# A change to a kernel

A Trainium2 kernel in Tile. Each change is traced through the code before it is run; then its result is given, and at the end why.

## The reference

~~~python
import math
import jax, jax.numpy as jnp
from jax import lax
import numpy as np
D_MODEL = 1024
BATCH = 1
SEQ = 1024
DEPTH = 1
CHUNK = 64
D_MIX = D_MODEL
GM_GROUPS = 8
GM_GROUP_DIM = 64
GM_WIDTH = GM_GROUPS * GM_GROUP_DIM
GM_BLOCK = 128
DN_HEADS = 4
DN_HEAD_DIM = 128
DN_WIDTH = DN_HEADS * DN_HEAD_DIM
DN_CONV = 4
D_IN = 2 * GM_WIDTH + 4 * DN_WIDTH + 2 * DN_HEADS
D_FF = 2816
EPS = 1e-6
kernel_name = "hybrid_gmlp_gated_deltanet_macaron"
def rmsnorm(x, g):
    xf = x.astype(jnp.float32)
    y = xf * lax.rsqrt(jnp.mean(xf * xf, axis=-1, keepdims=True) + EPS)
    return (y * g.astype(jnp.float32)).astype(x.dtype)
def layernorm(x, g, b):
    xf = x.astype(jnp.float32)
    mu = jnp.mean(xf, axis=-1, keepdims=True)
    var = jnp.mean(jnp.square(xf - mu), axis=-1, keepdims=True)
    y = (xf - mu) * lax.rsqrt(var + EPS)
    return (y * g.astype(jnp.float32) + b.astype(jnp.float32)).astype(x.dtype)
def l2norm(x):
    return x * lax.rsqrt(jnp.sum(x * x, axis=-1, keepdims=True) + EPS)
def swiglu(x, w_gate, w_up, w_down):
    return (jax.nn.silu(x @ w_gate) * (x @ w_up)) @ w_down
def chunk_causal_mask(n):
    c = jnp.arange(n) // CHUNK
    return c[None, :] <= c[:, None]
def spatial_gating(u, v, w_s, b_s, ln_g, ln_b):
    B, T, _ = v.shape
    v = layernorm(v, ln_g, ln_b)
    nb = T // GM_BLOCK
    vb = v.reshape(B, nb, GM_BLOCK, GM_GROUPS, GM_GROUP_DIM)
    w = jnp.where(chunk_causal_mask(GM_BLOCK)[None], w_s, 0.0).astype(v.dtype)
    mixed = jnp.einsum('gij,bnjgc->bnigc', w, vb) + b_s.T[:, :, None].astype(v.dtype)
    return u * mixed.reshape(B, T, GM_WIDTH)
def causal_dwconv(x, w):
    K, C = w.shape
    return lax.conv_general_dilated(
        x, w[:, None, :].astype(x.dtype), window_strides=(1,), padding=[(K - 1, 0)],
        dimension_numbers=('NWC', 'WIO', 'NWC'), feature_group_count=C)
def gated_delta_rule(q, k, v, beta, g):
    B, T, H, Dk = q.shape
    Dv = v.shape[-1]
    C = CHUNK
    N = T // C
    scale = Dk ** -0.5
    def to_chunks(t):
        return t.reshape(B, N, C, H, *t.shape[3:]).swapaxes(2, 3)
    q, k, v = to_chunks(q * scale), to_chunks(k), to_chunks(v)
    beta, g = to_chunks(beta), to_chunks(g)
    g = jnp.cumsum(g, axis=-1)
    tri = jnp.tril(jnp.ones((C, C), bool))
    strict = jnp.tril(jnp.ones((C, C), bool), -1)
    decay = jnp.exp(jnp.where(tri, g[..., :, None] - g[..., None, :], -jnp.inf))
    k_beta = k * beta[..., None]
    v_beta = v * beta[..., None]
    L = jnp.where(strict, jnp.einsum('bnhid,bnhjd->bnhij', k_beta, k) * decay, 0.0)
    eye = jnp.eye(C, dtype=L.dtype)
    rhs = jnp.concatenate([v_beta, k_beta * jnp.exp(g)[..., None]], axis=-1)
    sol = lax.linalg.triangular_solve(L + eye, rhs, left_side=True, lower=True,
                                      unit_diagonal=True)
    u_c, w_c = sol[..., :Dv], sol[..., Dv:]
    attn = jnp.where(tri, jnp.einsum('bnhid,bnhjd->bnhij', q, k) * decay, 0.0)
    g_last = g[..., -1]
    k_dec = k * jnp.exp(g_last[..., None] - g)[..., None]
    q_dec = q * jnp.exp(g)[..., None]
    xs = tuple(jnp.moveaxis(t, 1, 0) for t in (q_dec, k_dec, u_c, w_c, attn, g_last))
    def step(S, inp):
        qd, kd, uc, wc, a, gl = inp
        v_new = uc - jnp.einsum('bhcd,bhde->bhce', wc, S)
        o = jnp.einsum('bhcd,bhde->bhce', qd, S) + jnp.einsum('bhij,bhje->bhie', a, v_new)
        S = S * jnp.exp(gl)[..., None, None] + jnp.einsum('bhcd,bhce->bhde', kd, v_new)
        return S, o
    S0 = jnp.zeros((B, H, Dk, Dv), q.dtype)
    _, o = lax.scan(step, S0, xs)
    return jnp.moveaxis(o, 0, 1).swapaxes(2, 3).reshape(B, T, H, Dv)
def setup_inputs(seed: int = 0) -> dict:
    key = jax.random.key(seed)
    ks = jax.random.split(key, 24)
    f32 = jnp.float32
    L = DEPTH
    def nrm(k, shape, scale):
        return jax.random.normal(k, shape, f32) * scale
    def gain(k, shape):
        return 1.0 + 0.05 * jax.random.normal(k, shape, f32)
    dt = jnp.exp(jax.random.uniform(ks[13], (L, DN_HEADS), f32, math.log(1e-3), math.log(1e-1)))
    return {
        "x": jax.random.normal(ks[0], (BATCH, SEQ, D_MODEL), f32),
        "ffn1_norm": gain(ks[1], (L, D_MODEL)),
        "ffn1_w_gate": nrm(ks[2], (L, D_MODEL, D_FF), D_MODEL ** -0.5),
        "ffn1_w_up": nrm(ks[3], (L, D_MODEL, D_FF), D_MODEL ** -0.5),
        "ffn1_w_down": nrm(ks[4], (L, D_FF, D_MODEL), D_FF ** -0.5),
        "mix_norm": gain(ks[5], (L, D_MODEL)),
        "w_in": nrm(ks[6], (L, D_MODEL, D_IN), D_MODEL ** -0.5),
        "gm_ln_g": gain(ks[7], (L, GM_WIDTH)),
        "gm_ln_b": nrm(ks[8], (L, GM_WIDTH), 0.02),
        "gm_w_s": nrm(ks[9], (L, GM_GROUPS, GM_BLOCK, GM_BLOCK), GM_BLOCK ** -0.5),
        "gm_b_s": 1.0 + nrm(ks[10], (L, GM_GROUPS, GM_BLOCK), 0.1),
        "dn_conv_w": nrm(ks[11], (L, DN_CONV, 3 * DN_WIDTH), DN_CONV ** -0.5),
        "dn_a_log": jnp.log(jax.random.uniform(ks[12], (L, DN_HEADS), f32, 1.0, 16.0)),
        "dn_dt_bias": dt + jnp.log(-jnp.expm1(-dt)),
        "dn_norm": gain(ks[14], (L, DN_HEAD_DIM)),
        "w_out": nrm(ks[15], (L, D_MIX, D_MODEL), D_MIX ** -0.5),
        "ffn2_norm": gain(ks[16], (L, D_MODEL)),
        "ffn2_w_gate": nrm(ks[17], (L, D_MODEL, D_FF), D_MODEL ** -0.5),
        "ffn2_w_up": nrm(ks[18], (L, D_MODEL, D_FF), D_MODEL ** -0.5),
        "ffn2_w_down": nrm(ks[19], (L, D_FF, D_MODEL), D_FF ** -0.5),
        "final_norm": gain(ks[20], (D_MODEL,)),
    }
def reference(x, ffn1_norm, ffn1_w_gate, ffn1_w_up, ffn1_w_down, mix_norm, w_in,
              gm_ln_g, gm_ln_b, gm_w_s, gm_b_s, dn_conv_w, dn_a_log, dn_dt_bias, dn_norm,
              w_out, ffn2_norm, ffn2_w_gate, ffn2_w_up, ffn2_w_down, final_norm):
    B, T, _ = x.shape
    split_at = [GM_WIDTH, 2 * GM_WIDTH, 2 * GM_WIDTH + 3 * DN_WIDTH,
                2 * GM_WIDTH + 4 * DN_WIDTH, 2 * GM_WIDTH + 4 * DN_WIDTH + DN_HEADS]
    for l in range(DEPTH):
        x = x + 0.5 * swiglu(rmsnorm(x, ffn1_norm[l]), ffn1_w_gate[l], ffn1_w_up[l], ffn1_w_down[l])
        h = rmsnorm(x, mix_norm[l])
        p = h @ w_in[l]
        u_a, v_a, qkv, z, b_raw, a_raw = jnp.split(p, split_at, axis=-1)
        y_a = spatial_gating(jax.nn.gelu(u_a), jax.nn.gelu(v_a), gm_w_s[l], gm_b_s[l],
                             gm_ln_g[l], gm_ln_b[l])
        qkv = jax.nn.silu(causal_dwconv(qkv, dn_conv_w[l])).astype(jnp.float32)
        q, k, v = jnp.split(qkv, 3, axis=-1)
        q = l2norm(q.reshape(B, T, DN_HEADS, DN_HEAD_DIM))
        k = l2norm(k.reshape(B, T, DN_HEADS, DN_HEAD_DIM))
        v = v.reshape(B, T, DN_HEADS, DN_HEAD_DIM)
        beta = jax.nn.sigmoid(b_raw.astype(jnp.float32))
        g = -jnp.exp(dn_a_log[l].astype(jnp.float32)) * jax.nn.softplus(
            a_raw.astype(jnp.float32) + dn_dt_bias[l].astype(jnp.float32))
        o = gated_delta_rule(q, k, v, beta, g)
        zg = jax.nn.silu(z.astype(jnp.float32)).reshape(B, T, DN_HEADS, DN_HEAD_DIM)
        y_b = (rmsnorm(o, dn_norm[l]) * zg).reshape(B, T, DN_WIDTH).astype(x.dtype)
        x = x + jnp.concatenate([y_a, y_b], axis=-1) @ w_out[l]
        x = x + 0.5 * swiglu(rmsnorm(x, ffn2_norm[l]), ffn2_w_gate[l], ffn2_w_up[l], ffn2_w_down[l])
    return rmsnorm(x, final_norm)
_drawn_inputs = setup_inputs
def setup_inputs(seed=0):
    import zlib
    import numpy as np
    out = dict(_drawn_inputs(seed))
    spreads = {}
    factors = {'gm_ln_g': 3.557, 'gm_ln_b': 8.0, 'dn_norm': 3.428, 'ffn2_norm': 3.485}
    for name, (base, spread) in spreads.items():
        noise = np.random.default_rng([zlib.crc32(name.encode()), seed]).standard_normal(out[name].shape)
        drawn = base * np.exp(spread * noise) if base else spread * noise
        out[name] = __import__('jax').numpy.asarray(drawn.astype(out[name].dtype))
    for name, factor in factors.items():
        out[name] = (out[name] * factor).astype(out[name].dtype)
    return out
~~~

## The kernel

This version passes the check below. Parts that the changes do not touch are left out, as marked.

~~~python
# ... lines 1 to 4 stand in the diff
from concourse import mybir
from concourse._compat import with_exitstack
F32 = mybir.dt.float32
F32R = mybir.dt.float32r
AF = mybir.ActivationFunctionType
ALU = mybir.AluOpType
PSUM = bass.MemoryType.PSUM
DRAM = bass.MemoryType.DRAM
P = 128
T = 1024
D = 1024
KC = 8
NCH = 22
HEADS = 4
EPS = 1e-6
C_ID, C_TRI, C_TSW, C_REM, C_E, C_O, C_ML, C_MA = range(8)
NCONST = 8
@with_exitstack
def block_kernel(ctx: ExitStack, tc, a, out):
    nc = tc.nc
    def pool(stack, name, bufs=1, space=None):
        kw = {} if space is None else {"space": space}
        return stack.enter_context(tc.tile_pool(name=name, bufs=bufs, reuse_waits="tile", **kw))
    cp = pool(ctx, "cp")
    xp = pool(ctx, "xp", 8)
# ... lines 30 to 37 left out
    def mm(*args, **kw):
        nc.tensor.matmul(*args, **kw)
    def mm3(o, lh, ll, rh, rl, first, last, **kw):
        mm(o, lh, rh, start=first, stop=False, **kw)
        mm(o, lh, rl, start=False, stop=False, **kw)
        mm(o, ll, rh, start=False, stop=last, **kw)
    def split(h, l, src):
        nc.scalar.copy(h, src)
        nc.vector.tensor_tensor(l, src, h, op=ALU.subtract)
    def grow(name):
        g = cp.tile([P, D], F32, tag="grow", name="grow")
        nc.scalar.dma_start(g, a[name].to_broadcast([P, D]))
# ... lines 50 to 52 left out
    def rstd_of(src, junk, n):
        ms = sm.tile([P, 1], F32, tag="ms", name="ms", bufs=4)
        nc.scalar.activation(junk, src, AF.Square, accum_out=ms)
        rs = sm.tile([P, 1], F32, tag="rs", name="rs", bufs=4)
        nc.vector.tensor_scalar(rs, ms, 1.0 / n, EPS, op0=ALU.mult, op1=ALU.add)
        rpow(rs, rs, 1)
        return rs
    def normed(xt, g, xn, junk=None):
        rs = rstd_of(xt, xn if junk is None else junk, D)
        nc.vector.scalar_tensor_tensor(xn, xt, rs, g, op0=ALU.mult, op1=ALU.mult)
        return xn
    def act_tile(p=ap, tag="actT", name="actT", dt=F32R, **kw):
        return p.tile([P, 2, 4, 512], dt, tag=tag, name=name, **kw)
    def acts():
        return [[act_tile() for _ in range(2)] for _ in range(2)]
    def transposed(pp, blk):
        ps = bank(*pp)
        for i in range(4):
            nc.tensor.transpose(ps[:, i * P:(i + 1) * P], blk(i), ident)
        return ps.rearrange("p (c n) -> p c n", c=4)
    def to_T(pp, blk, tt, dst):
        sl = slice(tt * P, tt * P + P)
        for q in range(2):
            pv = transposed(pp, lambda i: blk(q * 4 + i))
# ... lines 77 to 122 stand in the diff
            self.put("B22", i, b22, nc.vector)
# ... lines 124 to 133 stand in the diff
        hd = [dr.tile([2, P, T], F32, tag=f"hd{i}", name=f"hd{i}") for i in range(NCH // 2)]
        def gtile(dt, name):
            return gp.tile([P, 2, 512], dt, tag="gsp", name=name, bufs=7)
        def load_gu(c):
            raw = []
            for j in range(2):
                r = gp.tile([P, 2, 512], F32, tag="graw", name="graw", bufs=2)
                nc.sync.dma_start(r, wgu[c][:, j * 1024:(j + 1) * 1024].rearrange("p (s n) -> p s n", s=2))
                raw.append(r)
            a11, a12, a21, a22 = raw[0][:, 0], raw[0][:, 1], raw[1][:, 0], raw[1][:, 1]
            def comb(n, u, v, op):
                f = gp.tile([P, 512], F32, tag="sf", name=n, bufs=3)
                nc.gpsimd.tensor_tensor(f, u, v, op=op)
                return f
            def sp(n, src):
                t = gtile(F32R, "g" + n)
                split(t[:, 0], t[:, 1], src)
                return t.rearrange("p s (k n) -> p s k n", k=4)
            g = {}
            s1 = comb("s1", a21, a22, ALU.add)
            g["B11"] = sp("a11", a11)
            s2 = comb("s2", s1, a11, ALU.subtract)
            g["T2"] = sp("s2", s2)
            g["T1"] = sp("s1", s1)
            s3 = comb("s3", a11, a21, ALU.subtract)
            g["T3"] = sp("s3", s3)
            g["B21"] = sp("a12", a12)
            s4 = comb("s4", a12, s2, ALU.subtract)
            g["B22"] = sp("s4", s4)
            g["T4"] = sp("a22", a22)
            gu_s[c] = g
        def gu(c, pp, sl=slice(0, 512)):
            g = gu_s[c]
            w = sl.stop - sl.start
            pa, pb, pc, pd = (bank(*pp)[:, :w] for _ in range(4))
            def prod(p, n, first, last):
                wt, x = g[n], B[n]
# ... lines 171 to 178 stand in the diff
            prod(pb, "T2", True, True)
            nc.vector.tensor_tensor(p1, pb, p1, op=ALU.add)
            prod(pc, "T1", True, False)
            nc.vector.tensor_tensor(e, pc, p1, op=ALU.add)
            prod(pd, "T3", True, False)
            nc.vector.tensor_tensor(up[:, 1], pd, e, op=ALU.add)
            prod(pa, "B21", False, True)
            nc.scalar.activation(sg[:, 0], pa, AF.Silu)
            prod(pc, "B22", False, True)
            nc.vector.tensor_tensor(sg[:, 1], pc, p1, op=ALU.add)
            nc.scalar.activation(sg[:, 1], sg[:, 1], AF.Silu)
            nc.vector.tensor_tensor(sg[:, 1], sg[:, 1], up[:, 1], op=ALU.mult)
            prod(pd, "T4", False, True)
            nc.vector.tensor_tensor(up[:, 0], pd, p1, op=ALU.add)
            nc.vector.tensor_tensor(sg[:, 0], sg[:, 0], up[:, 0], op=ALU.mult)
# ... lines 194 to 209 stand in the diff
        def load_x(x, pairs, th, dh):
            for i, q in enumerate(pairs):
                ks = slice(2 * i, 2 * i + 2)
                nc.sync.dma_start(x[:, 0, ks], hd[q][:, :, th * 512:th * 512 + 512].rearrange("j p n -> p j n"))
                nc.sync.dma_start(x[:, 1, ks], wd[2 * q:2 * q + 2][:, :, dh * 512:dh * 512 + 512].rearrange("j p n -> p j n"))
        def unit(l, r):
            u = bp.tile([P, 2, 2, 2, 512], F32R, tag="cmb", name="unit", bufs=3)
            for i, s in enumerate((l, r)):
                split(u[:, 0, i], u[:, 1, i], s)
            return u
        def group(p0, m, first, last):
            n = 2 * m
            if m == 1:
                ts = [ap.tile([P, 2, 2, 2, 512], F32, tag="actT", name="hx") for _ in range(2)]
                x1, x2, x3, x4 = ts[0][:, 0], ts[1][:, 1], ts[0][:, 1], ts[1][:, 0]
            else:
# ... lines 226 to 242 stand in the diff
                    tsl = slice(t * P, t * P + P)
                    for j in range(2):
                        mm3(ps[t], u[:, 0, 0, j, tsl], u[:, 1, 0, j, tsl], u[:, 0, 1, j], u[:, 1, 1, j],
                            first and j == 0, last and j == 1, skip_group_check=True)
                    if evac is not None:
                        evac(t, ps[t])
            def to_x(t, f):
                def ev(i, p):
                    xv = xts[t + i][:, f * 512:f * 512 + 512]
                    nc.vector.scalar_tensor_tensor(xv, p, 0.5, xv, op0=ALU.mult, op1=ALU.add)
                return ev
            def to_acc(i, p):
# ... lines 255 to 282 stand in the diff
            ]
            ps = None
            for f, pp, start, stop, ev in plan:
                for kp in range(m):
                    def prep(f=f, kp=kp):
                        return f(kp, slice(2 * kp, 2 * kp + 2))
                    def run(u, pp=pp, kp=kp, start=start, stop=stop, ev=ev):
                        nonlocal ps
                        if start and kp == 0:
                            ps = [bank(*pp) for _ in range(4)]
                        mms(ps, u, start and kp == 0, stop and kp == m - 1, ev if kp == m - 1 else None)
                    yield prep, run
        def pair(q):
            raw = ap.tile([P, 2, 2, T], F32, tag="actT", name="hx")
            nc.sync.dma_start(raw[:, 0], hd[q].rearrange("j p n -> p j n"))
            nc.sync.dma_start(raw[:, 1], wd[2 * q:2 * q + 2].rearrange("j p n -> p j n"))
            def prep(i):
                t = bp.tile([P, 2, 2, T], F32R, tag="cmb", name="unit", bufs=3)
                for j in range(2):
                    split(t[:, 0, j], t[:, 1, j], raw[:, i, j])
                return t
            return prep
        units = chain(group(0, 1, True, False), group(2, 2, False, False), group(6, 2, False, True))
        ahead = []
        for prep, run in units:
            ahead.append((run, prep()))
            if len(ahead) > 2:
                r, u = ahead.pop(0)
                r(u)
        prep = pair(10)
        r, u = ahead.pop(0)
        r(u)
        w = [prep(0)]
        r, u = ahead.pop(0)
# ... lines 317 to 322 stand in the diff
                fs = slice(f * 512, f * 512 + 512)
                p = bank(*X)
                for j in range(2):
# ... lines 326 to 332 stand in the diff
    odram = out.rearrange("o (t p) d -> o t p d", p=P)[0]
    xd = dr.tile([8, P, D], F32, tag="xd", name="xd")
    def load_x(src, ts):
        xs = {}
        for t in ts:
            xs[t] = xp.tile([P, D], F32, tag="x", name="x")
            nc.sync.dma_start(xs[t], src[t])
        return xs
    nc.scalar.dma_start(ident, a["cst"][:, 0:P])
    xs = load_x(xdram, (0, 4))
    g = grow("ffn1_norm")
    xs.update(load_x(xdram, (1, 5, 2, 6, 3, 7)))
    bgd = [dr.tile([P, BL], F32, tag=f"bg{i}", name=f"bg{i}") for i in range(2)]
    with ExitStack() as f1:
        ps = psums(f1, (4, 4))
# ... lines 348 to 364 stand in the diff
                st["hT"] = acts()
# ... lines 366 to 374 stand in the diff
        ps_m, ps_a, ps_s = psums(mid, (3, 3, 2))
        wp = pool(mid, "wp")
        ep = pool(mid, "ep")
        ts = pool(mid, "ts")
        up = pool(mid, "up")
        tl = pool(mid, "tl")
        lv = pool(mid, "lv")
        kp = pool(mid, "kp")
        yblk = middle(tc, nc, a, locals())
    with ExitStack() as f2:
        ps = psums(f2, (4, 4))
# ... lines 386 to 392 stand in the diff
                to_T((ps[1], "ax"), lambda c: yblk(t, c), j, yT[i])
        xs = load_x(xd, chain(*order))
        def w_out(i):
            for ch in range(4):
                ws = []
                for s in range(2):
                    raw = gp.tile([P, 2, 512], F32, tag="graw", name="graw", bufs=2)
                    nc.sync.dma_start(raw, a["wo"][ch][s].rearrange("p (q n) -> p q n", q=2))
                    for q in range(2):
                        w = gp.tile([P, 2, 512], F32R, tag="gsp", name="wo", bufs=7)
                        split(w[:, 0], w[:, 1], raw[:, q])
                        ws.append(w.rearrange("p s (k n) -> p s k n", k=2))
                for j, t in enumerate(order[i]):
                    tsl = slice(j * P, j * P + P)
                    p = bank(ps[0], "mm")[:, :256]
                    for k in range(KC):
                        w, y = ws[k // 2], yT[i][k // 4]
# ... lines 410 to 431 stand in the diff
def diag(d):
    return d[:, :32 * P].rearrange("b (r n) -> b r n", n=P)[:, :, :32]
def middle(tc, nc, a, L):
    ts, up, lv, kp, wp, xp, dr, sm, ep, late = (L[n] for n in ("ts", "up", "lv", "kp", "wp", "xp", "dr", "sm", "ep", "tl"))
    ps_m, ps_a, ps_s = L["ps_m"], L["ps_a"], L["ps_s"]
    bgd = L["bgd"]
    hT, ident = L["hT"], L["ident"]
    bank, mm, mm3, split, rpow = L["bank"], L["mm"], L["mm3"], L["split"], L["rpow"]
    csa = kp.tile([P, NCONST - 1, P], F32, tag="kst", name="csa", bufs=3)
    nc.scalar.dma_start(csa, a["cst"][:, P:].rearrange("p (c n) -> p c n", n=P))
    def K(i):
        return csa[:, i - 1]
    def rows(name, w):
        t = ts.tile([P, w], F32, tag=name, name=name)
        nc.scalar.dma_start(t, a[name].to_broadcast([P, w]))
# ... lines 447 to 452 left out
    def load_w(src):
        raw = wp.tile([P, src.shape[-1]], F32, tag="raw", name="raw", bufs=2)
        nc.sync.dma_start(raw, src)
        s = wp.tile([P, 2, src.shape[-1]], F32R, tag="wk", name="wk", bufs=4)
        split(s[:, 0], s[:, 1], raw)
        return s
    def token_major(srcs, n, evac, act, tiles=range(8)):
        for _ in token_steps(srcs, n, evac, act, tiles):
            pass
    def token_steps(srcs, n, evac, act, tiles=range(8)):
        ws = [load_w(s).rearrange("p s (k n) -> p s k n", k=4) for s in srcs]
        for t in tiles:
            h = act[t // 4]
            tsl = slice((t % 4) * P, (t % 4) * P + P)
            ps = bank(ps_m, "mm")
# ... lines 468 to 471 left out
            yield
    sp = {n: dr.tile([8, P, 512], F32, tag="sp" + n, name="sp" + n) for n in "zvm"}
    def spill(n, ch, func=None):
        def f(t, ps):
            e = ep.tile([P, 256], F32, tag="ev", name="ev", bufs=2)
            if func is None:
                nc.vector.tensor_copy(e, ps[:, :256])
            else:
                nc.scalar.activation(e, ps[:, :256], func)
            nc.sync.dma_start(sp[n][t][:, ch * 256:ch * 256 + 256], e)
# ... lines 482 to 486 left out
    token_major([a["wz0"][0], a["wz0"][1]], 264, ev_z0, hT)
# ... lines 488 to 496 left out
    nc.vector.tensor_tensor(hv(xa), av, dtb.unsqueeze(2).to_broadcast([P, HEADS, 8]), op=ALU.add)
# ... lines 498 to 504 left out
    nc.vector.tensor_tensor(xa, xa, na, op=ALU.add)
    nc.vector.tensor_scalar(xa, xa, -1.0, None, op0=ALU.mult)
    nc.vector.tensor_tensor(hv(xa), hv(xa), alog.unsqueeze(2).to_broadcast([P, HEADS, 8]), op=ALU.mult)
    psg = bank(ps_a, "ax")
    for i, c in enumerate((C_TRI, C_TSW, C_REM, C_E, C_O)):
        mm(psg[:, i * 32:(i + 1) * 32], K(c), xa, start=True, stop=True)
# ... lines 511 to 514 left out
    psr = bank(ps_a, "ax")
# ... lines 516 to 521 left out
    def decay(h):
        el = xp.tile([P, 2, 512], F32, tag="x", name="EL")
        ea = xp.tile([P, 2, 512], F32, tag="x", name="EA")
        for hf in range(2):
            r0 = h * 8 + hf * 4
            grb = lv.tile([P, 512], F32, tag="VT", name="grb", bufs=2)
            nc.sync.dma_start(grb, grd[:, r0 * P:(r0 + 4) * P].to_broadcast([P, 512]))
            lv_, av_ = v4(el[:, hf]), v4(ea[:, hf])
            nc.gpsimd.tensor_tensor(lv_, K(C_ML).unsqueeze(1).to_broadcast([P, 4, P]), v4(grb), op=ALU.subtract)
            nc.gpsimd.tensor_tensor(lv_, lv_, b4(gc[:, r0:r0 + 4]), op=ALU.add)
            nc.scalar.activation(lv_, lv_, AF.Exp)
            for t in range(4):
                nc.vector.scalar_tensor_tensor(av_[:, t], grb[:, tl(t)], gc[:, r0 + t:r0 + t + 1], K(C_MA), op0=ALU.subtract, op1=ALU.add)
# ... lines 535 to 537 left out
    for i in range(2):
        z = late.tile([P, 512], F32, tag=f"L32{i}", name=f"L32{i}")
        nc.gpsimd.memset(z, 0.0)
        L32z.append(z)
# ... lines 542 to 547 left out
    def tl(t):
        return slice(t * P, (t + 1) * P)
    def big(name, bufs=1):
        p = {"VT": lv, "rv": lv, "aT": lv, "u": up}.get(name, late)
        return p.tile([P, 512], F32, tag=name, name=name, bufs=bufs)
    def small(name):
        return sm.tile([P, 4], F32, tag=name, name=name)
    def four(lf, rf, pp=(ps_a, "ax")):
        ps = bank(*pp)
        for t in range(4):
            mm(ps[:, tl(t)], lf(t), rf(t), start=True, stop=True)
        return ps
    def fourT(f):
        ps = bank(ps_a, "ax")
# ... lines 562 to 564 left out
    def proj_conv(blk, dsts):
        w = load_w(a["wqkv"][blk]).rearrange("p s (k n) -> p s k n", k=KC)
        prev = None
        for half in range(2):
            h = hT[half]
            ps = bank(ps_m, "mm")
            for k in range(KC):
                mm3(ps, w[:, 0, k], w[:, 1, k], h[k // 4][:, 0, k % 4], h[k // 4][:, 1, k % 4], k == 0, k == KC - 1)
            pad = ts.tile([P, 515], F32, tag="pad", name="pad", bufs=2)
# ... lines 574 to 578 left out
            nc.scalar.copy(pad[:, 3:515], ps)
            acc = ep.tile([P, 512], F32, tag="acc", name="acc", bufs=2)
            nc.vector.tensor_scalar(acc, pad[:, 0:512], cw[:, blk, 0:1], None, op0=ALU.mult)
            for j in range(1, 4):
                nc.vector.scalar_tensor_tensor(acc, pad[:, j:j + 512], cw[:, blk, j:j + 1], acc, op0=ALU.mult, op1=ALU.add)
            d = dsts[half]
            nc.scalar.activation(d, acc if len(d.shape) == 2 else v4(acc), AF.Silu)
    def sumsq_pow(junk, src, scale, add, name):
        ss = small("ss" + name)
        for t in range(4):
            nc.scalar.activation(junk(t), src(t), AF.Square, accum_out=ss[:, t:t + 1])
        r = small("r" + name)
        nc.vector.tensor_scalar(r, ss, scale, add, op0=ALU.mult, op1=ALU.add)
        rpow(r, r, 4)
        return r
    def keys(h, fill):
        kst = [kp.tile([P, 3, 512], F32, tag="kst", name="kst", bufs=3) for _ in range(2)]
# ... lines 596 to 599 left out
        for _ in range(4):
            next(fill, None)
        for hf in range(2):
            KT, kd, rw = (kst[hf][:, i] for i in range(3))
            cs = slice(h * 8 + hf * 4, h * 8 + hf * 4 + 4)
# ... lines 605 to 618 left out
    def substitute():
        Lb = late.tile([P, 32, 32], F32, tag="XS", name="Lb", bufs=2)
        nc.sync.dma_start(Lb, diag(Ld))
        X = kp.tile([P, 32, 32], F32, tag="kst", name="X", bufs=3)
        nc.scalar.dma_start(X, a["i32"].to_broadcast([P, 1024]).rearrange("p (r c) -> p r c", r=32))
        tb = big("vn", 2)
        for j in range(31):
            n, w = 31 - j, j + 1
            tv = tb[:, :n * w].rearrange("p (n w) -> p n w", w=w)
            nc.vector.tensor_tensor(tv, Lb[:, j + 1:, j:j + 1].to_broadcast([P, n, w]),
                                    X[:, j:j + 1, :w].to_broadcast([P, n, w]), op=ALU.mult)
            nc.vector.tensor_tensor(X[:, j + 1:, :w], X[:, j + 1:, :w], tv, op=ALU.subtract)
        nc.sync.dma_start(diag(bgd[0]), X)
        Z = late.tile([P, 32, 32], F32, tag="XS", name="Zb", bufs=2)
        nc.vector.tensor_copy(Z, X.rearrange("p r c -> p c r"))
        nc.sync.dma_start(diag(bgd[1]), Z)
    def head(h):
        U, WQ, KS, AT, RQ = [], [], [], [], []
        ZZ = []
        for hf in range(2):
            u = h * 2 + hf
            ks = kp.tile([P, 3, 512], F32, tag="kst", name="ks", bufs=3)
            nc.sync.dma_start(ks, kst_d[u].rearrange("p (a n) -> p a n", a=3))
            KS.append(ks)
            XS = late.tile([P, 2, 512], F32, tag="XS", name="XS", bufs=2)
# ... lines 644 to 646 left out
            for c in range(2):
                r = slice(c * 64 + 32, c * 64 + 64)
                q = slice(c * 64, c * 64 + 32)
                nc.sync.dma_start(v4(L32)[r, :, q], full(Ld, u)[r, :, q])
            X32, Z = XS[:, 0], XS[:, 1]
            pp = four(lambda t: L32[:, tl(t)], lambda t: Z[:, tl(t)])
            Pm = big("rv", 2)
            nc.scalar.copy(Pm, pp)
            qp = four(lambda t: X32[:, tl(t)], lambda t: Pm[:, tl(t)])
            nc.vector.tensor_tensor(Z, Z, qp, op=ALU.subtract)
            wq = xp.tile([P, 4, 256], F32, tag="x", name="wq")
            WQ.append(wq)
            wps = four(lambda t: ks[:, 2, tl(t)], lambda t: Z[:, tl(t)])
            wv = wps.rearrange("p (t c n) -> p t c n", t=4, c=2)
            nc.scalar.copy(wq[:, :, 0:64], wv[:, :, 0])
            nc.vector.tensor_copy(wq[:, :, 192:256], wv[:, :, 1])
            ZZ.append(Z)
        VT = [big("VT", 2) for _ in range(2)]
        proj_conv(8 + h, VT)
        proj_conv(h, [w[:, :, 64:192] for w in WQ])
        for hf in range(2):
            cs = slice(h * 8 + hf * 4, h * 8 + hf * 4 + 4)
# ... lines 669 to 671 left out
            up = four(lambda t: ZZ[hf][:, tl(t)], lambda t: rv[:, tl(t)])
            u = big("u", 2)
            nc.scalar.copy(u, up)
            wq, ks = WQ[hf], KS[hf]
            qps = fourT(lambda t: wq[:, t, 64:192])
            rq = sumsq_pow(lambda t: qps[:, tl(t)], lambda t: qps[:, tl(t)], P, P * EPS, "q")
            aps = four(lambda t: ks[:, 0, tl(t)], lambda t: wq[:, t, 64:192])
# ... lines 679 to 684 left out
            if hf == 0:
                oh = xp.tile([P, 8, P], F32, tag="x", name="oh")
                o_h[h] = oh
                S = late.tile([P, P], F32, tag="S", name="S", bufs=2)
                nc.gpsimd.memset(S, 0.0)
            kd = ks[:, 1]
            vn = big("vn", 2)
            ov = oh[:, hf * 4:hf * 4 + 4]
            for t in range(4):
                col = h * 8 + hf * 4 + t
                for c in range(2):
                    me = slice(c * 64, c * 64 + 64)
                    ot = slice(64 - c * 64, 128 - c * 64)
                    ps = bank(ps_s, "sc")
                    mm(ps[:, :P], wq[:, t, c * P:(c + 1) * P], S, start=True, stop=True)
                    nc.vector.tensor_tensor(vn[me, tl(t)], u[me, tl(t)], ps[me, :P], op=ALU.subtract)
                    nc.scalar.activation(ov[me, t], ps[ot, :P], AF.Copy, scale=ex[ot, 1, col:col + 1])
                    ds = bank(ps_s, "sc")
                    mm(ds[:, :P], kd[me, tl(t)], vn[me, tl(t)], start=True, stop=True)
                    Sn = late.tile([P, P], F32, tag="S", name="S", bufs=2)
                    nc.vector.scalar_tensor_tensor(Sn, S, ex[:, 3 + c, col:col + 1], ds[:, :P], op0=ALU.mult, op1=ALU.add)
                    S = Sn
            avp = four(lambda t: aT[:, tl(t)], lambda t: vn[:, tl(t)])
            nc.vector.tensor_tensor(ov, v4(avp), ov, op=ALU.add)
# ... lines 709 to 712 left out
            nc.vector.tensor_scalar(ro, sso, 1.0 / P, EPS, op0=ALU.mult, op1=ALU.add)
# ... lines 714 to 720 left out
    def tm(name, ch, ev):
        w = a[f"w{name}"][ch]
        token_major([w[0], w[1]], 256, ev, hT)
    def gm_consts():
# ... lines 725 to 727 left out
        bs = late.tile([P, 8], F32, tag="bs", name="bs")
        nc.scalar.dma_start(bs, a["gmb"])
        wsT = []
        for i in range(2):
# ... lines 732 to 734 left out
            wsT.append(w)
        return lng, lnb, bs, wsT
    def mix(t, v, gm):
        lng, lnb, bs, wsT = gm
        st = sm.tile([P, 6], F32, tag="bst", name="bst")
        nc.vector.bn_stats(st, v)
        mv = sm.tile([P, 2], F32, tag="bmv", name="bmv")
        nc.vector.bn_aggr(mv, st)
        rs = sm.tile([P, 1], F32, tag="brs", name="brs")
        nc.vector.tensor_scalar(rs, mv[:, 1:2], EPS, None, op0=ALU.add)
        rpow(rs, rs, 1)
        nc.vector.scalar_tensor_tensor(v, v, mv[:, 0:1], lng, op0=ALU.subtract, op1=ALU.mult)
        nc.vector.scalar_tensor_tensor(v, v, rs, lnb, op0=ALU.mult, op1=ALU.add)
    Vt = {}
    def ev_v(gm):
        def f(t, ps):
            if t % 2 == 0:
                Vt[t // 2] = kp.tile([P, 2, 512], F32, tag="kst", name="vm", bufs=3)
                nc.sync.dma_start(Vt[t // 2][:, :, 0:256], sp["v"][t:t + 2, :, 0:256].rearrange("t p n -> p t n"))
            Vs = Vt[t // 2]
            nc.scalar.activation(Vs[:, t % 2, 256:512], ps[:, :256], GELU)
            mix(t, Vs[:, t % 2], gm)
            if t % 2 == 1:
                for gh in range(2):
                    mp = bank(ps_a, "ax")
                    for g in range(4):
                        gg = gh * 4 + g
                        mm(mp[:, tl(g)], gm[3][gh][:, g], Vs[:, :, gg * 64:gg * 64 + 64], start=True, stop=True)
                    nc.vector.tensor_tensor(
                        Vs[:, :, gh * 256:gh * 256 + 256].rearrange("p t (g c) -> p g t c", g=4),
                        mp.rearrange("p (g t c) -> p g t c", g=4, t=2),
                        gm[2][:, gh * 4:gh * 4 + 4].unsqueeze(2).unsqueeze(3).to_broadcast([P, 4, 2, 64]), op=ALU.add)
                nc.sync.dma_start(sp["m"][t - 1:t + 1].rearrange("t p n -> p t n"), Vs)
        return f
    def ev_u(ch):
        def f(t, ps):
            e = ep.tile([P, 256], F32, tag="ev", name="ev", bufs=2)
            nc.scalar.activation(e, ps[:, :256], GELU)
            m = ep.tile([P, 256], F32, tag="acc", name="m", bufs=2)
            d = sp["m"][t][:, ch * 256:ch * 256 + 256]
            nc.sync.dma_start(m, d)
            nc.gpsimd.tensor_tensor(m, m, e, op=ALU.mult)
            nc.sync.dma_start(d, m)
        return f
    def steps(name, ch, ev):
        w = a[f"w{name}"][ch]
        return token_steps([w[0], w[1]], 256, ev, hT)
    fill = chain(token_steps([a["wz1"][0], a["wz1"][1]], 256, spill("z", 1), hT), steps("v", 0, spill("v", 0, GELU)))
# ... lines 783 to 793 left out
    for t in range(0, 8, 2):
        y = xp.tile([P, 2, 512], F32, tag="x", name="ya")
        nc.sync.dma_start(y, sp["m"][t:t + 2].rearrange("t p n -> p t n"))
        ya.append(y)
# ... lines 798 to 817 left out
def _layout(np, x, ffn1_norm, ffn1_w_gate, ffn1_w_up, ffn1_w_down, mix_norm, w_in, gm_ln_g, gm_ln_b, gm_w_s,
# ... lines 819 to 829 left out
    m = dict(
        x=x, ffn1_norm=ffn1_norm, mix_norm=mix_norm, ffn2_norm=ffn2_norm, final_norm=final_norm.reshape(1, D),
        f1gu=gu(ffn1_w_gate, ffn1_w_up), f1wd=ffn1_w_down.reshape(NCH, P, D),
        f2gu=gu(ffn2_w_gate, ffn2_w_up), f2wd=ffn2_w_down.reshape(NCH, P, D),
# ... lines 834 to 845 left out
def kernel(**inputs):
    import numpy as _np
    import concourse.bacc as _bacc
    import concourse.tile as _tile
    from concourse.bass_utils import run_bass_kernel_spmd as _run
# ... lines 851 to 853 left out
    for name, arr in laid.items():
        arrays[f"in_{name}_dram"] = arr
        args[name] = nc.dram_tensor(f"in_{name}_dram", arr.shape, mybir.dt.from_np(arr.dtype), kind="ExternalInput").ap()
# ... lines 857 to 862 left out
~~~

## The check

Each version is built for the chip and then run in the instruction-level simulator with its race detector on. The run must end, and the outputs must be finite and agree with the reference within bounds. A version can fail by a data race, a semaphore race, a deadlock, NaN or inf, wrong values, a read of memory that it has not written, or a refusal by the build. The simulator fills memory that was never written with NaN and refuses most reads of bytes that still belong to an earlier tile. Tile gives a tile its slot at its first write; tiles of one tag take their slots in the order in which the code first writes them, while other ready work may be reordered; a deadlock over slots is found when the kernel is built.

## Change 1, to the kernel above

~~~diff
--- before.py
+++ after.py
@@ -1,4 +1,5 @@
-from itertools import chain
+from functools import partial
+from itertools import chain, zip_longest
 from contextlib import ExitStack
 import concourse.bass as bass
 import concourse.tile as tile
@@ -77,46 +78,50 @@
             nc.scalar.copy(dst[q][:, 0, :, sl], pv)
             nc.vector.tensor_tensor(dst[q][:, 1, :, sl], pv, dst[q][:, 0, :, sl], op=ALU.subtract)
     class Combos:
-        def __init__(self, xts, g, qp, bp, pp):
-            self.xts, self.g, self.qp, self.bp, self.pp, self.B, self.f = xts, g, qp, bp, pp, {}, {}
-        def tile(self, n):
+        def __init__(self, g, qp, bp):
+            self.g, self.qp, self.bp, self.B, self.f = g, qp, bp, {}, {}
+        def put(self, n, i, src, eng):
             if n not in self.B:
                 if n in ("T1", "T3", "B21"):
                     self.B[n] = act_tile(self.bp, "cmb", n, bufs=3)
                 else:
                     self.B[n] = act_tile(name=n)
-            return self.B[n]
-        def put(self, n, i, src, eng):
-            t = self.tile(n)
-            sl = slice(i * P, i * P + P)
-            nc.scalar.copy(t[:, 0, :, sl], src)
-            eng.tensor_tensor(t[:, 1, :, sl], src, t[:, 0, :, sl], op=ALU.subtract)
-        def first(self, i):
-            f = [self.qp.tile([P, 2, 512], F32, tag="post", name="f", bufs=4) for _ in range(2)]
-            b11, t1, b12, t2 = (f[j][:, k].rearrange("p (c n) -> p c n", c=4) for j in range(2) for k in range(2))
-            self.f[i] = b11, t2
-            x1, x2 = (normed(self.xts[i + 4 * j], self.g, self.xts[i + 4 * j], f[j]) for j in range(2))
-            def tr(x, q):
-                return transposed(self.pp, lambda j: x[:, (q * 4 + j) * P:(q * 4 + j + 1) * P])
-            nc.scalar.copy(b11, tr(x1, 0))
-            self.put("B11", i, b11, nc.gpsimd)
-            yield
-            b12p = tr(x2, 0)
-            nc.vector.tensor_tensor(t1, b12p, b11, op=ALU.subtract)
-            nc.scalar.copy(b12, b12p)
-            b22p = tr(x2, 1)
+            t = self.B[n][:, :, :, i * P:i * P + P]
+            nc.scalar.copy(t[:, 0], src)
+            eng.tensor_tensor(t[:, 1], src, t[:, 0], op=ALU.subtract)
+        def first(self, i, pp, xs, xns, late=False):
+            u, v = (self.qp.tile([P, 2, 512], F32, tag="post", name="f", bufs=4) for _ in range(2))
+            for x, xn, junk in zip(xs, xns, (u, v)):
+                normed(x, self.g, xn, junk)
+            def tr(j, q):
+                return transposed(pp, lambda c: xns[j][:, (q * 4 + c) * P:(q * 4 + c + 1) * P])
+            t3, t1, t2, t4 = (f[:, k].rearrange("p (c n) -> p c n", c=4) for f in (u, v) for k in range(2))
+            b11p = tr(0, 0)
+            nc.scalar.copy(t3, b11p)
+            self.put("B11", i, b11p, nc.vector)
+            yield
+            b12p = tr(1, 0)
+            nc.vector.tensor_tensor(t1, b12p, t3, op=ALU.subtract)
+            b22p = tr(1, 1)
             nc.vector.tensor_tensor(t2, b22p, t1, op=ALU.subtract)
             self.put("T2", i, t2, nc.vector)
             yield
             self.put("T1", i, t1, nc.gpsimd)
             yield
-            nc.vector.tensor_tensor(b12, b22p, b12, op=ALU.subtract)
-            nc.scalar.copy(b11, b22p)
-            self.put("T3", i, b12, nc.gpsimd)
-            yield
-            b21p = tr(x1, 1)
-            nc.vector.tensor_tensor(t2, b21p, t2, op=ALU.subtract)
+            nc.gpsimd.tensor_tensor(t3, t2, t3, op=ALU.subtract)
+            self.put("T3", i, t3, nc.gpsimd)
+            yield
+            b21p = tr(0, 1)
+            nc.vector.tensor_tensor(t4, b21p, t2, op=ALU.subtract)
             self.put("B21", i, b21p, nc.vector)
+            yield
+            if late:
+                nc.scalar.copy(t2, b22p)
+                self.f[i] = t2, t4
+                return
+            self.put("B22", i, b22p, nc.vector)
+            yield
+            self.put("T4", i, t4, nc.gpsimd)
             yield
         def second(self, i):
             b22, t4 = self.f[i]
@@ -124,10 +129,10 @@
             yield
             self.put("T4", i, t4, nc.gpsimd)
             yield
-        def run(self, *parts):
-            for _ in zip(*(chain(*(getattr(self, p)(i) for p in ps)) for i, ps in parts)):
-                pass
-    def ffn(cb, wgu, wd, ps, gp, qp, bp, reload, emit, before={}):
+    def together(*parts):
+        for _ in zip_longest(*parts):
+            pass
+    def ffn(cb, wgu, wd, ps, gp, qp, bp, rest, emit, before={}):
         A, X = (ps[0], "mm"), (ps[1], "ax")
         gu_s = {}
         B = cb.B
@@ -171,8 +176,12 @@
                 for k in range(4):
                     mm3(p, wt[:, 0, k], wt[:, 1, k], x[:, 0, k, sl], x[:, 1, k, sl], first and k == 0, last and k == 3, skip_group_check=True)
             def post(n):
-                return qp.tile([P, 2, 512], F32, tag="post", name=n, bufs=4)[:, :, :w]
-            pe, up, sg = post("pe"), post("up"), post("sg")
+                return qp.tile([P, 2, 512], F32, tag="post", name=n, bufs=4)
+            if w == 512:
+                pe, up, sg = post("pe"), post("up"), post("sg")
+            else:
+                both, sg = post("pe"), post("sg")
+                pe, up, sg = both[:, :, :w], both[:, :, w:], sg[:, :, :w]
             p1, e = pe[:, 0], pe[:, 1]
             prod(pa, "B11", True, False)
             nc.scalar.copy(p1, pa)
@@ -194,16 +203,14 @@
             nc.sync.dma_start(hd[c // 2][c % 2].rearrange("p (b n) -> p b n", b=2)[:, :, sl], sg)
         load_gu(0)
         gu(0, A, slice(0, 256))
-        cb.run((2, ("first", "second")), (3, ("first", "second")))
+        rest(X)
         gu(0, A, slice(256, 512))
-        xts = None
+        xts = {}
         for c in range(1, NCH):
             load_gu(c)
             gu(c, (A, X)[c % 2])
             for f in before.get(c, ()):
-                f()
-            if c == 2:
-                xts = reload()
+                f(xts)
         acc = [gtile(F32, "acc") for _ in range(2)]
         def accu(t):
             return acc[t // 2][:, t % 2]
@@ -226,17 +233,18 @@
                 x1, x3, x4, x2 = (ap.tile([P, 2, 4, 512], F32, tag="actT", name="hx") for _ in range(4))
             k0, k1 = range(p0, p0 + m), range(p0 + m, p0 + 2 * m)
             load_x(x1, k0, 0, 0)
+            load_x(x2, k1, 0, 0)
             load_x(x3, k0, 1, 1)
             load_x(x4, k1, 1, 1)
-            load_x(x2, k1, 0, 0)
-            def sub(o, u, v, op=ALU.subtract):
-                nc.gpsimd.tensor_tensor(o, u, v, op=op)
+            def sub(o, u, v, op=ALU.subtract, eng=nc.gpsimd):
+                eng.tensor_tensor(o, u, v, op=op)
+            other = nc.vector if first else nc.gpsimd
             st = {}
             for kp in range(m):
                 ks = slice(2 * kp, 2 * kp + 2)
                 s1, t1 = gtile(F32, "s1"), gtile(F32, "t1")
                 sub(s1, x3[:, 0, ks], x4[:, 0, ks], ALU.add)
-                sub(t1, x3[:, 1, ks], x1[:, 1, ks])
+                sub(t1, x3[:, 1, ks], x1[:, 1, ks], eng=other)
                 st[kp] = s1, t1
             def mms(ps, u, first, last, evac):
                 for t in range(4):
@@ -255,28 +263,35 @@
                 nc.vector.tensor_tensor(accu(i), p, accu(i), op=ALU.add)
             def new_acc(i, p):
                 nc.scalar.copy(accu(i), p)
+            def fold(t, f, i):
+                xv = xts[t][:, f * 512:f * 512 + 512]
+                nc.gpsimd.tensor_tensor(xv, xv, accu(i), op=ALU.add)
             def end_acc(i, p):
                 to_acc(i, p)
-                for t, f in ((i, 1), (i + 4, 1), (i + 4, 0)):
-                    to_x(t, f)(0, accu(i))
+                nc.scalar.mul(accu(i), accu(i), 0.5)
+                fold(i, 1, i)
+                fold(i + 4, 0, i)
+            def end_x(i, p):
+                to_x(4, 1)(i, p)
+                fold(i + 4, 1, i)
             def p1(kp, ks):
                 u = unit(x1[:, 0, ks], x1[:, 1, ks])
                 s1, t1 = st[kp]
-                sub(x3[:, 0, ks], x1[:, 0, ks], x3[:, 0, ks])
-                sub(x1[:, 0, ks], s1, x1[:, 0, ks])
-                sub(x3[:, 1, ks], x4[:, 1, ks], x3[:, 1, ks])
+                sub(x1[:, 0, ks], s1, x1[:, 0, ks], eng=other)
                 sub(x1[:, 1, ks], x4[:, 1, ks], t1)
                 return u
             def p2(kp, ks):
                 u = unit(x2[:, 0, ks], x2[:, 1, ks])
                 sub(x2[:, 0, ks], x2[:, 0, ks], x1[:, 0, ks])
                 sub(x2[:, 1, ks], x2[:, 1, ks], x1[:, 1, ks])
+                sub(x3[:, 0, ks], x4[:, 0, ks], x1[:, 0, ks])
+                sub(x3[:, 1, ks], x4[:, 1, ks], x3[:, 1, ks])
                 return u
             plan = [
                 (p1, A, True, False, new_acc if first else to_acc),
                 (p2, A, False, True, to_x(0, 0)),
                 (lambda kp, ks: unit(x1[:, 0, ks], x1[:, 1, ks]), X, True, True, end_acc if last else to_acc),
-                (lambda kp, ks: unit(*st[kp]), A, True, False, to_x(4, 1)),
+                (lambda kp, ks: unit(*st[kp]), A, True, False, end_x if last else to_x(4, 1)),
                 (lambda kp, ks: unit(x2[:, 0, ks], x4[:, 1, ks]), A, False, True, to_x(0, 1)),
                 (lambda kp, ks: unit(x3[:, 0, ks], x3[:, 1, ks]), X, True, False, to_x(4, 1)),
                 (lambda kp, ks: unit(x4[:, 0, ks], x2[:, 1, ks]), X, False, True, to_x(4, 0)),
@@ -317,6 +332,7 @@
         r(u)
         w.append(prep(1))
         h, w = w
+        done = [None, None]
         for t in range(8):
             tsl = slice(t * P, t * P + P)
             for f in range(2):
@@ -326,7 +342,13 @@
                     mm3(p, h[:, 0, j, tsl], h[:, 1, j, tsl], w[:, 0, j, fs], w[:, 1, j, fs], j == 0, j == 1)
                 xv = xts[t][:, fs]
                 nc.vector.scalar_tensor_tensor(xv, p, 0.5, xv, op0=ALU.mult, op1=ALU.add)
-            emit(t, xts[t])
+            done.append(emit(t, xts[t]))
+            for f in done[t:t + 1]:
+                if f is not None:
+                    f()
+        for f in done[8:]:
+            if f is not None:
+                f()
     def psums(stack, n):
         return [pool(stack, f"ps{i}", k, PSUM) for i, k in enumerate(n)]
     xdram = a["x"].rearrange("o (t p) d -> o t p d", p=P)[0]
@@ -348,17 +370,19 @@
         gp = pool(f1, "gp")
         qp = pool(f1, "qp")
         bp = pool(f1, "bp")
-        cb = Combos(xs, g, qp, bp, (ps[1], "ax"))
-        cb.run(*((i, ("first", "second")) for i in range(2)))
+        cb = Combos(g, qp, bp)
+        def pair(i, pp):
+            return cb.first(i, pp, (xs[i], xs[i + 4]), (xs[i], xs[i + 4]))
+        together(pair(0, (ps[1], "ax")), pair(1, (ps[0], "mm")))
         st = {}
-        def background(u):
+        def background(u, _):
             zer = gp.tile([P, 512], F32, tag="sf", name="zer", bufs=3)
             nc.gpsimd.memset(zer, 0.0)
             for b in bgd:
                 nc.sync.dma_start(full(b, u), zer.rearrange("p (t n) -> p t n", t=4))
-        def reload1():
+        def after(xts):
             st["gm"] = grow("mix_norm")
-            return load_x(xdram, range(8))
+            xts.update(load_x(xdram, range(8)))
         def to_mid(t, xt):
             nc.sync.dma_start(xd[t], xt)
             if t == 0:
@@ -366,9 +390,12 @@
                 st["xn"] = bp.tile([P, 4, D], F32, tag="cmb", name="xn", bufs=3)
             xn = st["xn"][:, t % 4]
             normed(xt, st["gm"], xn)
-            to_T((ps[1], "ax"), lambda c: xn[:, c * P:(c + 1) * P], t % 4, st["hT"][t // 4])
-        ffn(cb, a["f1gu"], a["f1wd"], ps, gp, qp, bp, reload1, to_mid,
-            {4 + 2 * u: [lambda u=u: background(u)] for u in range(8)})
+            return lambda: to_T((ps[1], "ax"), lambda c: xn[:, c * P:(c + 1) * P], t % 4, st["hT"][t // 4])
+        before = {4 + 2 * u: [partial(background, u)] for u in range(8)}
+        before[2] = [after]
+        def rest1(pp):
+            together(pair(2, pp), pair(3, pp))
+        ffn(cb, a["f1gu"], a["f1wd"], ps, gp, qp, bp, rest1, to_mid, before)
         hT = st["hT"]
     g2 = grow("ffn2_norm")
     with ExitStack() as mid:
@@ -386,7 +413,7 @@
         bp = pool(f2, "bp")
         gp = pool(f2, "gp")
         qp = pool(f2, "qp")
-        order = ((0, 1, 4, 5), (2, 3, 6, 7))
+        order = ((0, 4, 1, 5), (2, 6, 3, 7))
         yT = acts()
         for i in range(2):
             for j, t in enumerate(order[i]):
@@ -410,22 +437,29 @@
                         mm3(p, y[:, 0, k % 4, tsl], y[:, 1, k % 4, tsl], w[:, 0, k % 2], w[:, 1, k % 2], k == 0, k == KC - 1)
                     xv = xs[t][:, ch * 256:ch * 256 + 256]
                     nc.vector.tensor_tensor(xv, xv, p, op=ALU.add)
-            for t in order[i]:
-                nc.sync.dma_start(xd[t], xs[t])
+        cb = Combos(g2, qp, bp)
+        pp = (ps[1], "ax")
         w_out(0)
-        cb = Combos(xs, g2, qp, bp, (ps[1], "ax"))
-        cb.run((0, ("first",)), (1, ("first",)))
+        for t in order[0]:
+            nc.sync.dma_start(xd[t], xs[t])
+        for i in range(2):
+            xi = xs[i], xs[i + 4]
+            together(cb.first(i, pp, xi, xi, True))
         w_out(1)
-        cb.run((0, ("second",)), (1, ("second",)))
+        def pair(i):
+            xn = [xp.tile([P, D], F32, tag="x", name="xn") for _ in range(2)]
+            return cb.first(i, pp, (xs[i], xs[i + 4]), xn)
+        together(cb.second(0), cb.second(1), pair(2))
         st = {}
-        def reload2():
+        def after(xts):
+            xts.update({t: xs[t] for t in order[1]})
+            xts.update(load_x(xd, order[0]))
             st["gf"] = grow("final_norm")
-            return load_x(xd, range(8))
         def fin(t, xt):
             o = gp.tile([P, D], F32, tag="gsp", name="o", bufs=7)
             normed(xt, st["gf"], o)
             nc.sync.dma_start(odram[t], o)
-        ffn(cb, a["f2gu"], a["f2wd"], ps, gp, qp, bp, reload2, fin)
+        ffn(cb, a["f2gu"], a["f2wd"], ps, gp, qp, bp, lambda pp: together(pair(3)), fin, {2: [after]})
 BL = 32 * P + 32
 def full(d, u):
     return d[u * 16:u * 16 + 16].rearrange("(t b) x -> t (b x)", t=4)[:, :P * P].rearrange("t (i n) -> i t n", n=P)
~~~

### Trace

1. The diff, hunk by hunk.
- Imports: `partial`, `zip_longest`.
- `Combos`: the constructor shrinks, `tile` folds into `put`, and `first` takes `pp, xs, xns, late`. It touches "post" (4 slots), "actT", "cmb" (3) and the transpose banks.
- `run` becomes `together`.
- `gu`: half-width calls use two "post" tiles.
- `ffn`: `rest(X)`, a dict `xts`, and callbacks `f(xts)`.
- `group`: load order, engines, S3/T3 moved to `p2`, and the accumulator folded on gpsimd.
- Last loop: `emit` may return a delayed callable.
- f1: pair 1 uses `ps[0]`, and `to_T` is delayed.
- f2: new `order`, pair 2 and 3 out of place, and a reload of four x tiles only.

2. `first`: the names. `(f[:, k] ... for f in (u, v) for k in range(2))` yields u0, u1, v0, v1, bound to t3, t1, t2, t4. The Square junk fills u and v before, and each part is then rewritten before being read: t3 by `copy(t3, b11p)`, t1 by `b12p - t3`, t2 by `b22p - t1`, t4 by `b21p - t2`. Values: T1 = B12-B11 and T2 = B22-T1. T3 is `t2 - t3` = B22-B12+B11-B11 = B22-B12, the old value. T4 = B21-T2 as before. t2 is unchanged when t4 reads it; in the late form `copy(t2, b22p)` comes after that read. `second` then unpacks `b22, t4` in that order.

3. Operands. gpsimd gets t1, t3, t2, t4, all "post" SBUF tiles. The puts with PSUM sources (B11, B21, B22) pass `nc.vector`, with one PSUM input and `t[:, 0]` in SBUF. The Trainium skill's PSUM page bars GpSimd from PSUM and two PSUM inputs on VectorE; neither occurs. `self.B[n][:, :, :, sl]` then `t[:, 0]` gives [P,4,128], the shape the old index gave.

4. Banks. Can two generators in one 4-bank pool starve each other (`rest1` runs pairs 2 and 3 on X)? First writes: b11p(2), b11p(3), b12p(2), b22p(2), b12p(3), b22p(3), b21p(2), b21p(3). Held long are only the two b22p banks, until B22. Each b12p dies once T1 is formed, so b21p takes freed banks; four are live at most. Even if b21p(3) had to follow b22p(2), the reads of b22p(2) need nothing from b21p(3). In f1 pair 0 uses ax and pair 1 uses mm, and `gu(0, A)` takes the mm banks after.

5. "post", 4 slots. Pairs 0 and 1 use 4, half `gu` uses 2, pairs 2 and 3 use 4, and half `gu` uses 2, each set dead before the next. In f2 the late firsts leave v0 and v1 live through `w_out(1)`; u0 and u1 are dead, since self.f holds only t2 and t4, both in v. pair(2) takes those two. `second(0)` and `second(1)` free v0 and v1 before `gu` asks for two.

6. Half-width `gu`: w = 256, `both[:, :, :256]` is pe and `both[:, :, 256:]` is up; both have 256 columns and are disjoint. `sg[:, :, :w]` fits the store `[:, :, sl]`. The first call reads B columns 0:256, i = 0, 1: complete in f1 after `together(pair(0..), pair(1..))`, and in f2 after `second(0), second(1)`. The second call reads 256:512, after `rest`.

7. "actT" and "cmb" in f2. The ap slot count is not printed. yT[0]'s two tiles die after `w_out(0)`, then B11 and T2 are first written; yT[1]'s die after `w_out(1)`, then B22 and T4. The late split keeps the live count at four, as the old first/second split did. "cmb" gets T1, T3, B21 in order, three slots.

8. "x", 8 slots, in f2. Eight xs are loaded. pair(2) writes two xn, taking slots from 0, 4, 1, 5, whose last readers are the xd stores and the transposes of the late firsts, all earlier. pair(3) takes two more. At c = 2 the live tiles are xs[2], [6], [3], [7]; the four xn are spent, and `load_x(xd, order[0])` takes their slots. Does xd hold the unnormed rows? `dma_start(xd[t], xs[t])` for order[0] precedes the in-place `normed`. Rows 2, 6, 3, 7 are never overwritten because xn is separate, so skipping their xd store loses nothing. `g2` is last read in pair(3), before `grow("final_norm")` reuses its tag.

9. `order` (0,4,1,5): `to_T(..., j, yT[i])` and `tsl` in `w_out` both index by j of the same tuple, so rows agree.

10. `group`. x1 = (A11, B11), x2 = (A12, B21), x3 = (A21, B12), x4 = (A22, B22). `p1` forms S2 = S1-A11 and T2 = B22-T1 after its unit. `p2` forms S4, T4, then x3[0] = A22-S2 = A11-A21 = S3, and x3[1] = B22-B12 = T3. x3's unit is the sixth plan entry, after every `p2`; s1 and t1 read x3 earlier. "gsp": 2 acc + 4 = 6 of 7. The new load order only moves x2 ahead of x3 and x4; all four are loaded before s1.

11. The fold. After the last P6, acc holds P1+P6. It is halved on ACT, then added to (i,1) and (i+4,0), and by `end_x` to (i+4,1): C12, C21, C22, the same three targets. `end_x` runs at P5, plan entry four, after `end_acc` at entry three, so acc is already halved. Its factor is right: `xv + acc` with acc already × 0.5. gpsimd operands are SBUF only.

12. Delayed transposes. `done` starts with two None, so at trip t `done[t]` is emit(t-2)'s: t = 0 and 1 nothing, t = 2 runs tile 0, t = 7 runs tile 5, and `done[8:]` runs 6 and 7. Suspicion: "cmb" has three slots, and h and w hold two, so would a second xn tile starve? By the line numbers, `if t == 0:` is line 364, hT is 365 and `st["xn"] = bp.tile(...)` is 366, in the same branch. One xn tile with four parts exists. Trip 4 overwrites part 0, whose transposes were emitted in trip 2; the tracked write-after-read holds it. The lambda binds per-call `xn` and `t`. `fin` returns None, which is skipped.

13. Callbacks and names: `partial(background, u)` called with xts matches `(u, _)`. Key 2 does not collide with 4..18. `xts` is a dict, filled at c = 2, before `group` reads it. f1's `pair` and `st` are rebound in f2 only after f1's calls ended; the `pair(q)` inside `ffn` is local. The names `middle` takes from `locals()` are still present.

14. Weighing. No certain fault was met on any path. The riskiest new access is pair(2)/pair(3) writing new "x" tiles while only half of xs is reloaded at c = 2; it is closed by `for t in order[0]: nc.sync.dma_start(xd[t], xs[t])` ahead of the in-place normalisation. What remains is the unseen slot count of ap and the scheduler's treatment of the interleaved banks. The forecast is a pass.

Verdict before the run: it passes the check (chance of passing: 88 in 100).

### Result

The version passed the check.

## Why change 1 passed

A near version gave wrong values:

~~~text
output 0 (1, 1024, 1024): relative error 1.168e+00 (under 2e-2 is asked for); farthest at (0, 573, 71): 2.3674769401550293 for -3.4612481594085693
~~~

From that version to this one:

~~~diff
--- before.py
+++ after.py
@@ -96,5 +96,5 @@
             def tr(j, q):
                 return transposed(pp, lambda c: xns[j][:, (q * 4 + c) * P:(q * 4 + c + 1) * P])
-            (t3, t1), (t2, t4) = ((f[:, k].rearrange("p (c n) -> p c n", c=4) for k in range(2)) for f in (u, v))
+            t3, t1, t2, t4 = (f[:, k].rearrange("p (c n) -> p c n", c=4) for f in (u, v) for k in range(2))
             b11p = tr(0, 0)
             nc.scalar.copy(t3, b11p)
~~~

The easiest place to break is the naming of the four scratch views in `first`: `t3, t1, t2, t4 = (f[:, k]... for f in (u, v) for k in range(2))`. It is one flat generator, so each view is taken while `f` has its proper value, giving u0, u1, v0, v1, four separate buffers.

The near version nests a generator for `k` inside one for `f`. Unpacking the outer one finishes it before the inner ones run, and both inner ones then look up `f`, by then `v`. So t3 and t2 are both v0, and t1 and t4 both v1. T1 and T2 still come out right. But `t2 = b22p - t1` overwrites B11, so `nc.gpsimd.tensor_tensor(t3, t2, t3, op=ALU.subtract)` gives 0 in place of B22-B12. That also zeroes t2, so t4 becomes B21 in place of B21-T2. The accesses stay ordered and finite, which agrees with the message: wrong values, relative error 1.168, and no race or NaN. The message names no tile; the aliasing is read from the code, and this line is the only one that differs. The deciding rule is Python's late lookup in generators, seen in the code and stated by no skill page.

On a chip. No chip run of this version is shown, and a pass in the simulator leaves that open.

The trace in hindsight. The forecast was right. Step 2 decided it: it bound the names to u0, u1, v0, v1 and followed each value to T1, T2, T3 and T4, which is where the near version fails. It did not say why the flat form is safe, and step 14 called the "x" slots the riskiest access instead. Recounted and right: eight bank writes in step 4, 6 of 7 "gsp" in step 10, `done[t]` as trip t-2 in step 12. Step 7 rested on the slot count of `ap`, which is not printed, and step 12 inferred the `t == 0` branch from line numbers; step 4 left the bank schedule partly open. The pass settles those doubts for the build and the simulator only.

To carry over. When several tile views are unpacked from a comprehension, work out which buffer each name receives, and look for an inner generator that reads the outer loop's variable only after that loop has ended. Then run the in-place updates on those buffers by value.
